# A change to a kernel

A Trainium2 kernel in Tile. Each change is traced through the code before it is run; then its result is given, and at the end why.

## The inputs

From the reference program:

~~~python
D_MODEL = 1024
BATCH = 1
SEQ = 1024
DEPTH = 2
DEC_BATCH = 8
DEC_SEQ = 8
PAST_LEN = 8192
PAGE_SIZE = 128
HEAD_DIM = 64
D_SB = D_MODEL // 2
SB_HEADS = D_SB // HEAD_DIM
D_RW = D_MODEL - D_SB
RW_HEADS = D_RW // HEAD_DIM
LORA_W = 64
LORA_A = 64
LORA_G = 128
P_RW = 3 * D_RW + LORA_W + LORA_A + LORA_G
P_AB = 3 * D_SB + P_RW
D_CONV = D_MODEL
CONV_W = 3
D_FF = -(-8 * D_MODEL // (3 * 256)) * 256
Q_BLOCK = 128
N_AB_LAYERS = (DEPTH + 1) // 2
N_CONV_LAYERS = DEPTH // 2
RMS_EPS = 1e-6
GN_EPS = 64e-5
SB_BIAS_INIT = -8.0
kernel_name = 'stickbreak_rwkv7_shortconv_hybrid_step'
~~~

The reference program's inputs, by name, type and shape:

~~~text
x_prompt: float32 [1, 1024, 1024]
x_sample: float32 [8, 8, 1024]
cache_k: float32 [1, 640, 128, 8, 64]
cache_v: float32 [1, 640, 128, 8, 64]
state_wkv: float32 [1, 8, 8, 64, 64]
state_shift: float32 [1, 8, 1792]
state_conv: float32 [1, 8, 2, 1024]
page_table: int32 [8, 64]
norm_mix: float32 [2, 1024]
norm_ffn: float32 [2, 1024]
w_in_ab: float32 [1, 1024, 3328]
q_norm: float32 [1, 64]
k_norm: float32 [1, 64]
sb_bias: float32 [1, 8]
mu_rw: float32 [1, 1792]
w0: float32 [1, 512]
w2: float32 [1, 64, 512]
a0: float32 [1, 512]
a2: float32 [1, 64, 512]
g2: float32 [1, 128, 512]
k_k: float32 [1, 512]
k_a: float32 [1, 512]
r_k: float32 [1, 8, 64]
lnx_w: float32 [1, 512]
lnx_b: float32 [1, 512]
w_out_ab: float32 [1, 1024, 1024]
w_in_c: float32 [1, 1024, 3072]
conv_w: float32 [1, 3, 1024]
w_out_c: float32 [1, 1024, 1024]
w_gate: float32 [2, 1024, 2816]
w_up: float32 [2, 1024, 2816]
w_down: float32 [2, 2816, 1024]
~~~

## The kernel

This version passes the check below. Parts that the changes do not touch are left out, as marked.

~~~python
from contextlib import ExitStack
import numpy as np
import concourse.bass as bass
import concourse.tile as tile
from concourse import mybir
F32 = mybir.dt.float32
F32R = mybir.dt.float32r
I32 = mybir.dt.int32
AF = mybir.ActivationFunctionType
ALU = mybir.AluOpType
AX = mybir.AxisListType
PSUM = bass.MemoryType.PSUM
DRAM = bass.MemoryType.DRAM
P = 128
D = 1024
KT = D // P
TP = 1024
NB = 8
DS = 8
TS = NB * DS
T = TP + TS
CH = [(0, 364), (364, 364), (728, 360)]
CW = 364
# ... lines 24 to 26 left out
NM = 14
P_RW = NM * P
NFF = 22
RMS_EPS = 1e-6
GN_EPS = 64e-5
DECAY = float(np.exp(np.float64(-0.5)))
NEG = -1.0e30
HALF = [(0, 512), (512, 576)]
# ... lines 35 to 40 stand in the diff
ROFF = {}
_o = 0
# ... lines 43 to 61 left out
    same = (h4[:, None] == h4[None, :]) & (q[:, None] == q[None, :])
# ... lines 63 to 66 left out
    b, tt = np.arange(NB), np.arange(TS)
    ok = ((g == 3)[:, None, None] & (tt[None, None, :] // DS == b[None, :, None])
          & ((tt % DS)[None, None, :] < q[:, None, None]))
# ... lines 70 to 80 left out
class Kern:
    def __init__(self, tc, I, O, stop=None):
        self.tc, self.nc, self.I, self.O = tc, tc.nc, I, O
        self.stop = stop
    def c(self, name):
        o, n = self.coff[name]
        if o < CKEEP:
            return self.consts[:, o:o + n]
        return self.consts2[:, o - CKEEP:o - CKEEP + n]
    def col(self, name, k):
        o = ROFF[name] + k
        return self.cols[:, o:o + 1]
    def split(self, hi, lo, src, eng=None):
        nc = self.nc
        nc.scalar.copy(hi, src)
        (eng or nc.vector).tensor_tensor(lo, src, hi.bitcast(F32), op=ALU.subtract)
    def load_w(self, pool, w, cols, tag, bufs, rbufs=2, eng=None):
        nc = self.nc
        k, n = w.shape[0] // P, len(cols) * P
        raw = pool.tile([P, k, n], F32, tag=tag + "r", name=tag + "r", bufs=rbufs)
        j = 0
        while j < len(cols):
            e = j + 1
            while e < len(cols) and cols[e] == cols[e - 1] + 1:
                e += 1
            nc.sync.dma_start(out=raw[:, :, j * P:e * P],
                              in_=w[:, cols[j] * P:(cols[j] + e - j) * P].rearrange("(k p) n -> p k n", p=P))
            j = e
        hi = pool.tile([P, k, n], F32R, tag=tag + "h", name=tag + "h", bufs=bufs)
        lo = pool.tile([P, k, n], F32R, tag=tag + "l", name=tag + "l", bufs=bufs)
        self.split(hi, lo, raw, eng)
        return hi, lo
    def mm3(self, out, st, mv, n, first=True, last=True):
# ... lines 114 to 120 left out
    def norm(self, x, gname, g0, hi, lo, wk, ps):
        nc = self.nc
        for c0, n in CH:
            sl = slice(c0, c0 + n)
            acc = wk.tile([P, CW], F32, tag="nacc", name="nacc")
            for k in range(KT):
                if k == 0:
                    nc.scalar.activation(acc[:, :n], x[:, k, sl], AF.Square)
                else:
                    sq = wk.tile([P, CW], F32, tag="nsq", name="nsq")
                    nc.scalar.activation(sq[:, :n], x[:, k, sl], AF.Square)
                    nc.vector.tensor_tensor(acc[:, :n], acc[:, :n], sq[:, :n], op=ALU.add)
            ms = ps.tile([P, 512], F32, tag="tr", name="ms")
            nc.tensor.matmul(ms[:, :n], self.c("mean"), acc[:, :n], start=True, stop=True)
            r = wk.tile([P, CW], F32, tag="nr", name="nr", bufs=1)
            t = wk.tile([P, CW], F32, tag="nt", name="nt", bufs=1)
            r, t = r[:, :n], t[:, :n]
            nc.scalar.activation(t, ms[:, :n], AF.Ln, bias=self.eps_rms)
            nc.scalar.activation(r, t, AF.Exp, scale=-0.5)
            nc.vector.tensor_tensor(t, r, r, op=ALU.mult)
            nc.vector.scalar_tensor_tensor(t, ms[:, :n], RMS_EPS, t, op0=ALU.add, op1=ALU.mult)
            nc.vector.tensor_scalar(t, t, -0.5, 1.5, op0=ALU.mult, op1=ALU.add)
            nc.vector.tensor_tensor(r, r, t, op=ALU.mult)
            for k in range(KT):
                h = wk.tile([P, CW], F32, tag="nh", name="nh")
                nc.vector.scalar_tensor_tensor(h[:, :n], x[:, k, sl], self.col(gname, g0 + k), r,
                                               op0=ALU.mult, op1=ALU.mult)
                self.split(hi[:, k, sl], lo[:, k, sl], h[:, :n],
                           nc.gpsimd if k % 2 else nc.vector)
    def setup(self, cp, cb, ps):
        nc, I = self.nc, self.I
# ... lines 152 to 173 left out
        pt = ps.tile([P, 512], F32, tag="tr", name="pt")
        nc.tensor.transpose(pt[:, :P], rows, self.c("ident"))
# ... lines 176 to 183 left out
        self.mhalf = cb.tile([P, 8], F32, name="mhalf")
# ... lines 185 to 204 left out
        for dst, ostep, istep, nm in ((self.kidx, 16, 1, "kp"), (self.vidx, 1, 4, "vp")):
            pg = cb.tile([P, NB * 16], I32, name=nm)
            for a in range(4):
                src = bass.AP(tensor=pt_d.tensor, offset=pt_d.offset + a * ostep,
# ... lines 209 to 219 stand in the diff
        self.d_bk = dp.tile([P, 4, NCH, P], F32, name="d_bk")
        self.d_vt = dp.tile([T, 512], F32, name="d_vt")
        self.d_bon = dp.tile([P, 4, T], F32, name="d_bon")
        self.d_sg = dp.tile([P, T], F32, name="d_sg")
        self.d_l = dp.tile([4, 2, NCH, 64, 64], F32, name="d_l")
        self.shT = cb.tile([P, NM, 1 + NB], F32, name="shT")
# ... lines 226 to 228 left out
        w_in = I["w_in_ab"][0]
        with ExitStack() as es:
            ps = es.enter_context(tc.tile_pool(name="psA", bufs=2, space=PSUM))
            hp = es.enter_context(tc.tile_pool(name="hA", bufs=1))
# ... lines 233 to 262 stand in the diff
            def work(n):
                for _ in range(n):
# ... lines 265 to 273 stand in the diff
                        acc = ps.tile([P, 512], F32, tag="mm", name="rwm", bufs=3)
                        self.mm3(acc[:, :n],
                                 lambda k: (wh[:, k, mm * P:(mm + 1) * P], wl[:, k, mm * P:(mm + 1) * P]),
                                 lambda k: (hi[:, k, c0:c0 + n], lo[:, k, c0:c0 + n]), KT)
# ... lines 278 to 287 left out
            for blk in range(6):
# ... lines 289 to 291 left out
                for i in [8] + list(range(8)):
# ... lines 293 to 298 left out
                    res = ev.tile([P, 256], F32, tag="res", name="res", bufs=3)[:n]
                    if part < 2:
                        sq = ev.tile([P, 256], F32, tag="sq", name="sq")
                        ss = ev.tile([P, 4], F32, tag="ss", name="ss")
# ... lines 303 to 308 left out
                        r3 = res.rearrange("p (h d) -> p h d", d=HD)
                        nc.vector.tensor_tensor(r3, a.rearrange("p (h d) -> p h d", d=HD),
                                                rr[:n].unsqueeze(2).to_broadcast([n, 4, HD]), op=ALU.mult)
                        gn = (self.qg, self.kg)[part]
# ... lines 313 to 320 stand in the diff
                        nc.sync.dma_start(out=oo[i * P:i * P + n, cs] if i < 8 else oo[:, cs], in_=res)
# ... lines 322 to 337 stand in the diff
        nc.scalar.activation(x, x, AF.Ln, bias=1.0)
# ... lines 339 to 351 stand in the diff
        self.rmask = ev.tile([P, HW], F32, name="rmask", bufs=1)
        nc.gpsimd.memset(self.rmask, 1.0)
        nc.gpsimd.memset(self.rmask[:, 0:512:64], 0.0)
        nc.gpsimd.memset(self.rmask[:, 512::DS], 0.0)
    def rw_mix(self, m, hf, raw, x):
        nc = self.nc
# ... lines 358 to 364 stand in the diff
        nc = self.nc
        self.lw = ev.tile([P, T], F32, name="lw", bufs=1)
        for hf in range(2):
            t0, nt = HALF[hf]
            self.rw_mix(12, hf, raw, self.lw[:, t0:t0 + nt])
        th = self.lw[0:64, :]
        nc.scalar.activation(th, th, AF.Exp, scale=2.0)
# ... lines 372 to 375 left out
        for hf in range(2):
# ... lines 377 to 384 left out
        ident = self.c("ident")
        pc = slice(pr * P, (pr + 1) * P)
        for hf in range(2):
# ... lines 388 to 409 left out
            RK = ev.tile([P, 9, P], F32, tag="RK", name="RK", bufs=1)
            BK = ev.tile([P, 9, P], F32, tag="BK", name="BK", bufs=1)
# ... lines 412 to 457 left out
                tr = ps.tile([P, 4, P], F32, tag="tr", name="trv")
# ... lines 459 to 466 left out
            LL = ev.tile([P, 9, 64], F32, tag="LL", name="LL", bufs=1)
# ... lines 468 to 478 left out
    def stick(self, pool, z, n, bias, init, mask=None, msl=None, tag="s", bufs_z=4, bufs_e=3, width=512):
        nc = self.nc
        zb = pool.tile([P, width], F32, tag=tag + "z", name=tag + "z", bufs=bufs_z)
        e = pool.tile([P, width], F32, tag=tag + "e", name=tag + "e", bufs=bufs_e)
        zz, ee = zb[:, :n], e[:, :n]
# ... lines 484 to 515 stand in the diff
            nc.gpsimd.memset(t, 0.0)
            self.qbd.append(t)
        self.osT = sp.tile([P, 4, TS], F32, name="osT", bufs=1)
# ... lines 519 to 522 left out
    def sample_scores(self, b, sp, ps, out):
        nc = self.nc
# ... lines 525 to 549 stand in the diff
                kT = sp.tile([P, 2048], F32, tag="kT", name="kT", bufs=2)
                nc.vector.transpose(kT, kr)
                kv = kT.rearrange("p (s c t) -> p c t s", s=4, c=16)
                for h, c in SCORES:
                    if True:
                        nc.tensor.matmul(
                            z[h // 4][(h % 4) * 32:(h % 4) * 32 + 32, jj * P:(jj + 1) * P],
                            qbd[:, 2 * h + c].rearrange("p q g -> p (q g)"), kv[:, 2 * h + c],
                            start=c == 0, stop=c == 1, tile_position=(0, (h % 4) * 32))
# ... lines 559 to 565 stand in the diff
            nc.vector.tensor_copy(tot[:, hg:hg + 1], st[hg])
        cps = ps.tile([P, 512], F32, tag="tr", name="cps")
        nc.tensor.matmul(cps[:, :2], self.c("negtri"), tot, start=True, stop=True)
        ncar = sp.tile([P, 2], F32, tag="ncar", name="ncar", bufs=2)
        nc.vector.tensor_copy(ncar, cps[:, :2])
        for hg in range(2):
            for pc in range(5):
# ... lines 573 to 581 stand in the diff
        wn = vp.tile([TS, 2, 32, 4], F32, tag="wn", name="wn", bufs=1)
        nc.vector.tensor_copy(wn.rearrange("p a c g -> p (a c g)"), tr[:TS, :256])
        for hg in range(2):
            nc.tensor.matmul(acc[hg * 32:(hg + 1) * 32, :], wn[:, hg, :, 3], self.vn[:, hg * 256:(hg + 1) * 256],
                             start=True, stop=False, tile_position=(0, hg * 32))
        for j4 in (3, 2, 1, 0):
            wt = vp.tile([P, 4, 2, 32, 4], F32, tag="wt", name="wt", bufs=2)
            for hg in range(2):
                tr = ps.tile([P, 4, P], F32, tag="tr", name="trw")
                for s in range(4):
                    nc.tensor.transpose(tr[:, s, :], w[hg][j4][:, s::4], self.c("ident"))
                dst = wt[:, :, hg].rearrange("p s c g -> p s (c g)")
                if hg:
                    nc.vector.tensor_copy(dst, tr)
# ... lines 596 to 602 stand in the diff
                    in_offset=bass.IndirectOffsetOnAxis(ap=self.vidx[:, ci:ci + 1], axis=0))
                for s in range(4):
                    for hg in range(2):
                        ct = (s % 2) * 2 + hg
                        o = s * 512 + hg * 256
                        nc.tensor.matmul(acc[ct * 32:(ct + 1) * 32, :], wt[:, s, hg, :, g], vr[:, o:o + 256],
                                         start=(j4 == 3 and g == 0 and s == 1), stop=(j4 == 0 and g == 3 and s >= 2),
                                         tile_position=(0, ct * 32))
                yield
        m = vp.tile([P, 256], F32, tag="vm", name="vm", bufs=1)
        nc.vector.tensor_tensor(m, acc, self.c("hmask"), op=ALU.mult)
        ops = ps.tile([P, 512], F32, tag="tr", name="ops")
        for k in range(4):
            nc.tensor.matmul(ops[:, k * 8:(k + 1) * 8], m[:, (k % 2) * P:(k % 2 + 1) * P],
                             self.c("sel")[:, (k // 2) * 8:(k // 2) * 8 + 8], start=True, stop=True)
        nc.vector.tensor_copy(self.osT[:, :, b * 8:(b + 1) * 8],
                              ops[:, :32].rearrange("p (k q) -> p k q", k=4))
    def sample_stream(self, sp, vp, ps):
        self.sample_setup(sp, ps)
        prev = None
# ... lines 623 to 629 stand in the diff
                if vs:
                    next(vs)
                yield
            for it in (ks, vs):
                if it:
                    for _ in it:
                        pass
            prev = cur
        self.nc.sync.dma_start(out=self.d_o[0:4, :, TP:].rearrange("k p t -> p k t"), in_=self.osT)
    def prompt_stream(self, pp, ps):
        nc = self.nc
# ... lines 641 to 661 stand in the diff
                init = [0.0, 0.0]
                k1 = L
                while k1 > 0:
                    k0 = max(0, k1 - 512)
                    n = k1 - k0
                    nb = n // P
                    diag = k1 == L
# ... lines 669 to 675 left out
                    for par in range(2):
# ... lines 677 to 683 stand in the diff
                            nc.tensor.transpose(tr[:, a * P:(a + 1) * P], w[:, a * P:(a + 1) * P], self.c("ident"))
                        wT = pp.tile([P, 512], F32, tag="wT", name="wT", bufs=4)
                        nc.scalar.copy(wT[:, :n], tr[:, :n])
                        wTs.append(wT)
                    for a in range(nb):
                        kb = k0 // P + a
                        for par in range(2):
                            rows = slice(par * HD, (par + 1) * HD)
                            nc.tensor.matmul(o[rows, :P], ops["v"][:, kb, rows], wTs[par][:, a * P:(a + 1) * P],
# ... lines 693 to 700 stand in the diff
        TF = TT.rearrange("p a b -> p (a b)")
        nc.gpsimd.memset(TF, 0.0)
        nc.gpsimd.memset(TF[:, ::w + 1], 1.0)
        tmp = rp.tile([P, 256], F32, tag="tmp", name="tmp")[:n]
        for s in range(w - 1):
            a, b = s + 1, w - 1 - s
            tv = tmp[:, :a * b].rearrange("p (a b) -> p a b", a=a)
# ... lines 708 to 713 stand in the diff
        for p2 in range(2):
            LT = rp.tile([P, 32, 32], F32, tag="LT", name="LT")
            pairs = [(p, par, hb) for p in (2 * p2, 2 * p2 + 1) for par in range(2) for hb in range(2)]
# ... lines 717 to 753 stand in the diff
                            continue
                        try:
                            yield next(g)
                        except StopIteration as e:
# ... lines 758 to 764 stand in the diff
            ops = yield from self.rwkv_operands(16, rp, ps, 1)
            y, _ = yield from self.rwkv_chunks(16, None, ops, rp, ps)
            yield from self.rwkv_post(16, y, rp, ps)
        es.close()
    U_ = (slice(0, 64), slice(64, 128))
    V_ = (slice(64, 128), slice(0, 64))
    def rwkv_operands(self, c0, rp, ps, nb):
        nc = self.nc
        smp = c0 == 16
        nch = 1 if smp else 2
        t0 = c0 * 64
# ... lines 776 to 787 stand in the diff
            for c in range(nch):
                nc.sync.dma_start(out=LL[U_[par], :, c], in_=self.d_l[:, par, c0 + c].rearrange("p s t -> s p t"))
        for par in range(2):
            for c in range(nch):
                nc.sync.dma_start(out=A[U_[par], :, c, par, :64], in_=self.d_rk[U_[par], :, c0 + c, :64])
                src = self.d_vt[t0 + c * 64:t0 + c * 64 + 64].rearrange("s (p a i) -> s p a i", p=4, a=2)
# ... lines 794 to 799 left out
        for par in range(2):
            u, o = U_[par], V_[par]
            mo = mk[o, :64].unsqueeze(1).to_broadcast([64, m2, 64])
            for p2 in range(2):
# ... lines 804 to 808 left out
                zz = z.rearrange("p a c t -> p (a c) t")
# ... lines 810 to 814 left out
                    ar, ao = ar.rearrange("p a c t -> p (a c) t"), ao.rearrange("p a c t -> p (a c) t")
# ... lines 816 to 822 stand in the diff
                for c in range(nch):
                    nc.tensor.transpose(tr[:, p, c, :], BK[:, 2 * p2 + p, c, :], self.c("ident"))
            nc.scalar.copy(BT[:, 2 * p2:2 * p2 + 2], tr)
# ... lines 826 to 851 left out
    def rwkv_chunks(self, c0, H0, ops, rp, ps):
        nc, O = self.nc, self.O
        RK, A, LL, UV, HH, BT = ops
        smp = c0 == 16
        nch = 1 if smp else 2
# ... lines 857 to 863 stand in the diff
            u = U_[par]
            if c0 == 0:
                nc.gpsimd.memset(HH[u, :, 0, par, :], 0.0)
# ... lines 867 to 869 left out
        for c in range(nch):
# ... lines 871 to 890 left out
            if not smp:
# ... lines 892 to 898 left out
                for par in range(2):
                    u = U_[par]
                    dst = HN[u] if c == nch - 1 else HH[u, :, c + 1, par, :]
                    nc.vector.tensor_tensor(dst, St[u], SP[u], op=ALU.add)
            yp = ps.tile([P, 4, 64], F32, tag="acc", name="yacc")
            for p in range(4):
                if not smp:
                    for u, par in ((U_[0], 0), (U_[1], 1)):
                        nc.tensor.matmul(yp[u, p], HH[u, p, c, par, :], RK[u, p, c, 64:], start=True, stop=False)
                for u, par in ((U_[0], 0), (U_[1], 1)):
                    nc.tensor.matmul(yp[u, p], UV[:, p, c, par, :], A[:, p, c, par, 64:], start=smp, stop=True)
# ... lines 910 to 918 left out
                tr = ps.tile([P, 512], F32, tag="tr", name="trS")
                nc.tensor.transpose(tr[:64, :P], HN[:, p], self.c("ident"))
# ... lines 921 to 925 left out
    def rwkv_post(self, c0, y, rp, ps):
        nc = self.nc
# ... lines 928 to 940 stand in the diff
        z = zt()
        nc.tensor.matmul(z, self.c("bones"), sq, start=True, stop=True)
        nc.scalar.activation(sq, z, AF.Ln, scale=1.0 / HD, bias=self.eps_gn)
        nc.scalar.activation(sq, sq, AF.Exp, scale=-0.5)
        nc.vector.tensor_tensor(y, y, sq, op=ALU.mult)
        for p in range(4):
            nc.scalar.activation(y[:, p], y[:, p], AF.Identity, scale=self.col("lnx_w", p), bias=self.col("lnx_b", p))
        nc.gpsimd.tensor_tensor(y, y, bon, op=ALU.add)
# ... lines 949 to 956 left out
        nc, I = self.nc, self.I
        ident = self.c("ident")
# ... lines 959 to 969 left out
                tr = ps.tile([P, 4, P], F32, tag="tr", name="trS0")
# ... lines 971 to 984 left out
    def rwkv_sf(self, rp, ps, zt, BT, UV, S0T):
        nc, O = self.nc, self.O
        ident = self.c("ident")
        bm = self.c("bmask").unsqueeze(2).to_broadcast([P, NB, 64])
        ws = O["wkv_sample"][0].rearrange("(e c) h i j -> e c h i j", c=2)
        for p in range(4):
# ... lines 991 to 1000 left out
            tr = ps.tile([P, 4, P], F32, tag="tr", name="trSf")
# ... lines 1002 to 1009 left out
            yield 1
    def phase_b(self, cb, dp):
        nc, tc = self.nc, self.tc
# ... lines 1013 to 1043 stand in the diff
            ms = slice(m * P, (m + 1) * P)
            for c0, n in CH:
                acc = ps.tile([P, 512], F32, tag="mm", name="dn", bufs=6)
# ... lines 1047 to 1049 left out
    def load_rows(self, wp, w, k0, nk, bufs):
        nc = self.nc
        out = []
        for k in range(k0, k0 + nk):
            raw = wp.tile([P, D], F32, tag="wr", name="drw", bufs=3)
# ... lines 1055 to 1061 left out
        nc, I = self.nc, self.I
# ... lines 1063 to 1084 left out
        nc, I, O = self.nc, self.I, self.O
        self.norm(xT, "norm_mix", KT, hi, lo, wk, ps)
        bst = wk.tile([P, KT, NB, 2], F32, tag="bst", name="bst", bufs=1)
        st = wk.tile([2 * NB, D], F32, tag="y", name="st16", bufs=1)
        nc.sync.dma_start(out=st, in_=I["state_conv"].rearrange("l b w d -> (l b w) d"))
        tr = ps.tile([P, 512], F32, tag="tr", name="trc")
        for m in range(KT):
            nc.tensor.transpose(tr[:, m * 16:(m + 1) * 16], st[:, m * P:(m + 1) * P], self.c("ident")[:16, :16])
# ... lines 1093 to 1143 left out
        for hf in range(2):
            tr = ps.tile([P, 512], F32, tag="tr", name="tru")
            for m in range(4):
                nc.tensor.transpose(tr[:18, m * P:(m + 1) * P], ub[:, hf * 4 + m, :], self.c("ident"))
# ... lines 1148 to 1150 left out
    def phase_c(self):
        nc, tc, I, O = self.nc, self.tc, self.I, self.O
        with ExitStack() as es:
            ps = es.enter_context(tc.tile_pool(name="psC", bufs=2, space=PSUM))
            hp = es.enter_context(tc.tile_pool(name="hC", bufs=1))
            xT = hp.tile([P, KT, T], F32, name="xT")
# ... lines 1157 to 1177 left out
                        tr = ps.tile([P, 512], F32, tag="tr", name="try")
# ... lines 1179 to 1188 left out
    def build(self):
        tc = self.tc
        with ExitStack() as es:
            dp = es.enter_context(tc.tile_pool(name="dram", bufs=1, space=DRAM))
            cp = es.enter_context(tc.tile_pool(name="const", bufs=1))
            with tc.tile_pool(name="constb", bufs=1) as cb:
# ... lines 1195 to 1208 left out
def kernel(**inputs):
# ... lines 1210 to 1214 left out
    arrays, I, O = {}, {}, {}
# ... lines 1216 to 1218 left out
    for key, a in arrays.items():
        I[key[3:-5]] = nc.dram_tensor(key, a.shape, _mybir.dt.from_np(a.dtype), kind="ExternalInput").ap()
    for name, shape in _OUTS:
        O[name] = nc.dram_tensor(f"out_{name}_dram", shape, F32, kind="ExternalOutput").ap()
# ... lines 1223 to 1226 left out
~~~

## The check

Each version is built for the chip and then run in the instruction-level simulator with its race detector on. The run must end, and the outputs must be finite and agree with the reference within bounds. A version can fail by a data race, a semaphore race, a deadlock, NaN or inf, wrong values, a read of memory that it has not written, or a refusal by the build. The simulator fills memory that was never written with NaN and refuses most reads of bytes that still belong to an earlier tile. Tile gives a tile its slot at its first write; tiles of one tag take their slots in the order in which the code first writes them, while other ready work may be reordered; a deadlock over slots is found when the kernel is built.

## Change 1, to the kernel above

~~~diff
--- before.py
+++ after.py
@@ -35,6 +35,7 @@
 HW = 576
 NCH = 17
 RATE = 1.3
+RAWS = 6
 SCORES = [(4 * hg + h4, c) for hg in range(2) for c in range(2) for h4 in range(4)]
 ROWS = [("w0", 4), ("a0", 4), ("k_k", 4), ("k_a", 4), ("r_k", 4), ("lnx_w", 4), ("lnx_b", 4),
         ("mu_rw", 14), ("norm_mix", 16), ("norm_ffn", 16), ("conv_w", 24)]
@@ -209,11 +210,45 @@
                               ap=[[0, 32], [NPG, NB], [istep, 16]])
                 nc.sync.dma_start(out=pg[a * 32:(a + 1) * 32, :].rearrange("p (b j) -> p b j", b=NB), in_=src)
             nc.vector.tensor_scalar(dst, pg, 32.0, pf, op0=ALU.mult, op1=ALU.add)
+    def x_tile(self, i, hi, lo, h0, ev, ps):
+        nc, I = self.nc, self.I
+        n = P if i < 8 else TS
+        xt = ev.tile([P, 1 + T], F32, tag="raw", name="xt", bufs=RAWS)[:, :D]
+        src = I["x_prompt"][0, i * P:(i + 1) * P, :] if i < 8 else I["x_sample"].rearrange("b t d -> (b t) d")
+        nc.sync.dma_start(out=xt[:n], in_=src)
+        xe = ev.tile([P, 1 + T], F32, tag="raw", name="xe", bufs=RAWS)[:, :D].rearrange("p (a b) -> p a b", a=8)
+        ss = ev.tile([P, 2], F32, tag="xs", name="xs", bufs=2)
+        nc.scalar.activation(xe[:n].rearrange("p a b -> p (a b)"), xt[:n], AF.Square, accum_out=ss[:n, 0:1])
+        nc.gpsimd.tensor_scalar(ss[:n, 0:1], ss[:n, 0:1], 1.0 / D, RMS_EPS, op0=ALU.mult, op1=ALU.add)
+        nc.gpsimd.tensor_tensor(ss[:n, 1:2], ss[:n, 0:1], self.mhalf[:n, :1], op=ALU.pow)
+        xn = ev.tile([P, 1 + T], F32, tag="raw", name="xn", bufs=RAWS)[:, :D]
+        nc.vector.tensor_scalar(xn[:n], xt[:n], ss[:n, 1:2], None, op0=ALU.mult)
+        for hf in range(2):
+            tr = ps.tile([P, 4, P], F32, tag="tr", name="trx")
+            for k in range(4):
+                kk = hf * 4 + k
+                nc.tensor.transpose(tr[:, k, :n], xn[:n, kk * P:(kk + 1) * P], self.c("ident")[:n, :n])
+            for k in range(4):
+                kk = hf * 4 + k
+                g = self.col("norm_mix", kk)
+                dst = hi[:, kk, h0:h0 + n]
+                nc.scalar.activation(dst, tr[:, k, :n], AF.Copy, scale=g)
+                nc.vector.scalar_tensor_tensor(lo[:, kk, h0:h0 + n], tr[:, k, :n], g, dst.bitcast(F32),
+                                               op0=ALU.mult, op1=ALU.subtract)
+        for hf in range(2):
+            tr = ps.tile([P, 4, P], F32, tag="tr", name="tro")
+            for k in range(4):
+                kk = hf * 4 + k
+                nc.tensor.transpose(tr[:, k, :n], xt[:n, kk * P:(kk + 1) * P], self.c("ident")[:n, :n])
+            nc.scalar.copy(xe[:, hf * 4:hf * 4 + 4, :n], tr[:, :, :n])
+        nc.sync.dma_start(out=self.d_x[:, :, i * P:i * P + n], in_=xe[:, :, :n])
     def phase_a(self, cb, dp):
         nc, tc, I, O = self.nc, self.tc, self.I, self.O
         self.d_x = dp.tile([P, KT, T], F32, name="d_x")
-        self.d_q = dp.tile([T, 512], F32, name="d_q")
-        self.d_k = dp.tile([T, 512], F32, name="d_k")
+        self.d_q = dp.tile([TS, 512], F32, name="d_q")
+        self.d_k = dp.tile([TS, 512], F32, name="d_k")
+        self.d_qT = dp.tile([4, P, TP], F32, name="d_qT")
+        self.d_kT = dp.tile([4, P, TP], F32, name="d_kT")
         self.d_v = dp.tile([T, 512], F32, name="d_v")
         self.d_o = dp.tile([KT, P, T], F32, name="d_o")
         self.d_rk = dp.tile([P, 4, NCH, P], F32, name="d_rk")
@@ -233,30 +268,10 @@
             hi = hp.tile([P, KT, T], F32R, name="h_hi")
             lo = hp.tile([P, KT, T], F32R, name="h_lo")
             wp = es.enter_context(tc.tile_pool(name="wA", bufs=2))
-            with ExitStack() as e2:
-                xp = e2.enter_context(tc.tile_pool(name="xA", bufs=1))
-                wk = e2.enter_context(tc.tile_pool(name="wkA", bufs=2))
-                xT = xp.tile([P, KT, T], F32, name="xT0")
-                for i in range(9):
-                    n = P if i < 8 else TS
-                    xt = wk.tile([P, D], F32, tag="xt", name="xt", bufs=3)
-                    src = (I["x_prompt"][0, i * P:(i + 1) * P, :] if i < 8
-                           else I["x_sample"].rearrange("b t d -> (b t) d"))
-                    nc.sync.dma_start(out=xt[:n], in_=src)
-                    for hf in range(2):
-                        tr = ps.tile([P, 4, P], F32, tag="tr", name="trx")
-                        for k in range(4):
-                            kk = hf * 4 + k
-                            nc.tensor.transpose(tr[:, k, :n], xt[:n, kk * P:(kk + 1) * P],
-                                                self.c("ident")[:n, :n])
-                        dst = xT[:, hf * 4:hf * 4 + 4, i * P:i * P + n]
-                        if hf:
-                            nc.scalar.copy(dst, tr[:, :, :n])
-                        else:
-                            nc.vector.tensor_copy(dst, tr[:, :, :n])
-                nc.sync.dma_start(out=self.d_x, in_=xT)
-                self.norm(xT, "norm_mix", 0, hi, lo, wk, ps)
             ev = es.enter_context(tc.tile_pool(name="evA", bufs=2))
+            W = self.load_w(wp, w_in, [24, 25], "w", 2)
+            for i in range(9):
+                self.x_tile(i, hi, lo, i * P, ev, ps)
             self.rw_setup(ev, ps)
             gens = []
             raws = {}
@@ -265,9 +280,9 @@
                     if gens and next(gens[0], None) is None:
                         gens.pop(0)
             for blk in ((12, 13), (0, 4), (8, 1), (5, 9), (2, 6), (10, 3), (7, 11)):
-                wh, wl = self.load_w(wp, w_in, [12 + m for m in blk], "w", 2)
+                wh, wl = W if blk[0] == 12 else self.load_w(wp, w_in, [12 + m for m in blk], "w", 2)
                 for mm, m in enumerate(blk):
-                    raw = ev.tile([P, 1 + T], F32, tag="raw", name="raw", bufs=4)
+                    raw = ev.tile([P, 1 + T], F32, tag="raw", name="raw", bufs=RAWS)
                     raws[m] = raw
                     nc.gpsimd.memset(raw[:, 0:1], 0.0)
                     for c0, n in CH:
@@ -313,8 +328,19 @@
                         nc.vector.tensor_tensor(r3, r3, gn[:n].unsqueeze(1).to_broadcast([n, 4, HD]), op=ALU.mult)
                     else:
                         nc.scalar.copy(res, a)
-                    dd = (self.d_q, self.d_k, self.d_v)[part]
-                    nc.sync.dma_start(out=dd[tok, cs], in_=res)
+                    if part == 2:
+                        nc.sync.dma_start(out=self.d_v[tok, cs], in_=res)
+                    elif i == 8:
+                        nc.sync.dma_start(out=(self.d_q, self.d_k)[part][:, cs], in_=res)
+                    else:
+                        tr = ps.tile([P, 512], F32, tag="tr", name="trq")
+                        for a2 in range(2):
+                            nc.tensor.transpose(tr[:, a2 * P:(a2 + 1) * P], res[:, a2 * P:(a2 + 1) * P],
+                                                self.c("ident"))
+                        rT = ev.tile([P, 2, P], F32, tag="rT", name="rT")
+                        nc.scalar.copy(rT.rearrange("p a t -> p (a t)"), tr[:, :256])
+                        nc.sync.dma_start(out=(self.d_qT, self.d_kT)[part][2 * half:2 * half + 2, :, tok]
+                                          .rearrange("a p t -> p a t"), in_=rT)
                     if part:
                         oo = O[("k_" if part == 1 else "v_") + ("prompt" if i < 8 else "sample")]
                         oo = oo.rearrange("l b t h d -> (l b t) (h d)")
@@ -322,16 +348,17 @@
                     work(1)
             while gens:
                 work(1)
-            sh = ev.tile([1 + NB, P_RW], F32, tag="s8", name="sh", bufs=1)
-            for a in range(4):
-                m0, m1 = a * 4, min(a * 4 + 4, NM)
-                tr = ps.tile([P, 512], F32, tag="tr", name="trs")
-                for m in range(m0, m1):
-                    nc.tensor.transpose(tr[:1 + NB, (m - m0) * P:(m - m0 + 1) * P], self.shT[:, m, :],
-                                        self.c("ident"))
-                nc.vector.tensor_copy(sh[:, m0 * P:m1 * P], tr[:1 + NB, :(m1 - m0) * P])
-            nc.sync.dma_start(out=O["shift_prompt"].rearrange("l b p -> (l b) p"), in_=sh[0:1, :])
-            nc.sync.dma_start(out=O["shift_sample"].rearrange("l b p -> (l b) p"), in_=sh[1:1 + NB, :])
+            sh = ev.tile([P, P], F32, tag="rT", name="sh")
+            ns = NM * (1 + NB)
+            tr = ps.tile([P, 512], F32, tag="tr", name="trs")
+            nc.tensor.transpose(tr[:ns, :P], self.shT.rearrange("p m b -> p (m b)"), self.c("ident"))
+            nc.vector.tensor_copy(sh[:ns], tr[:ns, :P])
+            dp_ = O["shift_prompt"].rearrange("l b (m p) -> m (l b) p", p=P)
+            ds_ = O["shift_sample"].rearrange("l b (m p) -> m (l b) p", p=P)
+            for m in range(NM):
+                r = m * (1 + NB)
+                nc.sync.dma_start(out=dp_[m], in_=sh[r:r + 1, :])
+                nc.sync.dma_start(out=ds_[m], in_=sh[r + 1:r + 1 + NB, :])
     def sigm(self, x):
         nc = self.nc
         nc.vector.tensor_scalar(x, x, 1.0e18, None, op0=ALU.min)
@@ -339,13 +366,12 @@
         nc.scalar.activation(x, x, AF.Exp, scale=-1.0)
     def rw_setup(self, ev, ps):
         nc, I = self.nc, self.I
-        s8 = ev.tile([1 + NB, P_RW], F32, tag="s8", name="s8", bufs=1)
-        nc.sync.dma_start(out=s8[:NB], in_=I["state_shift"].rearrange("l b p -> (l b) p"))
-        self.sT0 = ev.tile([P, NM, NB], F32, name="sT0", bufs=1)
+        s8 = ev.tile([P, P], F32, name="s8", bufs=1)
+        nc.sync.dma_start(out=s8[:NB * NM], in_=I["state_shift"].rearrange("l b (m p) -> (l b m) p", p=P))
+        self.sT0 = ev.tile([P, NB * NM], F32, name="sT0", bufs=1)
         tr = ps.tile([P, 512], F32, tag="tr", name="trsh")
-        for m in range(NM):
-            nc.tensor.transpose(tr[:, m * NB:(m + 1) * NB], s8[:NB, m * P:(m + 1) * P], self.c("ident")[:NB, :NB])
-        nc.vector.tensor_copy(self.sT0.rearrange("p a b -> p (a b)"), tr[:, :NM * NB])
+        nc.tensor.transpose(tr[:, :NB * NM], s8[:NB * NM], self.c("ident")[:NB * NM, :NB * NM])
+        nc.vector.tensor_copy(self.sT0, tr[:, :NB * NM])
         self.w2 = ev.tile([P, 512], F32, name="w2", bufs=1)
         nc.sync.dma_start(out=self.w2[0:64, :], in_=I["w2"][0])
         nc.sync.dma_start(out=self.w2[64:128, :], in_=I["a2"][0])
@@ -358,7 +384,7 @@
         t0, nt = HALF[hf]
         nc.vector.tensor_tensor(x, raw[:, t0:t0 + nt], raw[:, 1 + t0:1 + t0 + nt], op=ALU.subtract)
         if hf:
-            nc.vector.tensor_tensor(x[:, TP - t0::DS], self.sT0[:, m, :], raw[:, 1 + TP::DS], op=ALU.subtract)
+            nc.vector.tensor_tensor(x[:, TP - t0::DS], self.sT0[:, m::NM], raw[:, 1 + TP::DS], op=ALU.subtract)
         nc.vector.scalar_tensor_tensor(x, x, self.col("mu_rw", m), raw[:, 1 + t0:1 + t0 + nt],
                                        op0=ALU.mult, op1=ALU.add)
     def rw_lora(self, raw, ev):
@@ -484,32 +510,26 @@
         nc.scalar.activation(zz, z, AF.Identity, bias=bias)
         if mask is not None:
             nc.gpsimd.tensor_tensor(zb[:, msl], zb[:, msl], mask, op=ALU.add)
-        nc.vector.tensor_scalar(ee, zz, 40.0, None, op0=ALU.min)
-        nc.scalar.activation(ee, ee, AF.Exp)
+        nc.scalar.activation(ee, zz, AF.Abs)
+        nc.scalar.activation(ee, ee, AF.Exp, scale=-1.0)
         nc.scalar.activation(ee, ee, AF.Ln, bias=1.0)
-        nc.vector.tensor_tensor(ee, ee, zz, op=ALU.max)
-        s = pool.tile([P, width], F32, tag=tag + "c", name=tag + "c", bufs=bufs_e)
-        ss = s[:, :n]
-        nc.vector.tensor_tensor_scan(ss[:, ::-1], ee[:, ::-1], ee[:, ::-1], init, op0=ALU.add, op1=ALU.bypass)
-        nc.gpsimd.tensor_tensor(zz, zz, ss, op=ALU.subtract)
+        nc.vector.scalar_tensor_tensor(ee, zz, 0.0, ee, op0=ALU.max, op1=ALU.add)
+        nc.vector.tensor_tensor_scan(ee[:, ::-1], ee[:, ::-1], ee[:, ::-1], init, op0=ALU.add, op1=ALU.bypass)
+        nc.gpsimd.tensor_tensor(zz, zz, ee, op=ALU.subtract)
         first = pool.tile([P, 1], F32, tag=tag + "f", name=tag + "f", bufs=4)
-        nc.vector.tensor_copy(first, s[:, 0:1])
+        nc.vector.tensor_copy(first, e[:, 0:1])
         return zb, first
     def sample_setup(self, sp, ps):
         nc = self.nc
-        qkv = sp.tile([TS, 2, 512], F32, tag="kr", name="qkv", bufs=2)
+        qkv = sp.tile([P, 2048], F32, tag="kv", name="qkv", bufs=4)[:TS, :1024].rearrange("p (a c) -> p a c", a=2)
         for a, d in enumerate((self.d_q, self.d_k)):
-            nc.sync.dma_start(out=qkv[:, a, :], in_=d[TP:, :])
-        self.qT4 = sp.tile([P, 2, 16, 32], F32, name="qT4", bufs=1)
-        self.knT = sp.tile([P, 2, 16, 32], F32, name="knT", bufs=1)
+            nc.sync.dma_start(out=qkv[:, a, :], in_=d)
+        self.qkT = sp.tile([P, 2, 16, 32], F32, name="qkT", bufs=1)
         for hf in range(2):
-            for g in range(4):
-                nc.vector.transpose(self.qT4[g * 32:(g + 1) * 32, hf].rearrange("p c t -> p (c t)"),
-                                    qkv[hf * 32:(hf + 1) * 32, 0, :])
-            nc.vector.transpose(self.knT[96:128, hf].rearrange("p c t -> p (c t)"),
-                                qkv[hf * 32:(hf + 1) * 32, 1, :])
-        self.vn = sp.tile([TS, 512], F32, name="vn", bufs=1)
-        nc.sync.dma_start(out=self.vn, in_=self.d_v[TP:, :])
+            for a, g in ((0, 0), (1, 3)):
+                nc.vector.transpose(self.qkT[g * 32:(g + 1) * 32, hf].rearrange("p c t -> p (c t)"),
+                                    qkv[hf * 32:(hf + 1) * 32, a, :])
+        self.vn = None
         self.qbd = []
         for a in range(2):
             t = sp.tile([P, 16, 8, 4], F32, name=f"qbd{a}", bufs=1)
@@ -525,25 +545,25 @@
         qbd = self.qbd[b % 2]
         for g in range(4):
             nc.gpsimd.tensor_copy(qbd[g * 32:(g + 1) * 32, :, :, g],
-                                  self.qT4[g * 32:(g + 1) * 32, b // 4, :, (b % 4) * 8:(b % 4) * 8 + 8])
+                                  self.qkT[0:32, b // 4, :, (b % 4) * 8:(b % 4) * 8 + 8])
         st = [None, None]
         D_ = [[None] * 5 for _ in range(2)]
-        zn = [ps.tile([P, 512], F32, tag="z", name="zn") for _ in range(2)]
+        zn = [ps.tile([P, 512], F32, tag="zs", name="zn") for _ in range(2)]
         for h, c in SCORES:
             if True:
                 nc.tensor.matmul(zn[h // 4][(h % 4) * 32:(h % 4) * 32 + 32, :TS],
                                  qbd[96:128, 2 * h + c].rearrange("p q g -> p (q g)"),
-                                 self.knT[96:128, :, 2 * h + c, :], start=c == 0, stop=c == 1,
+                                 self.qkT[96:128, :, 2 * h + c, :], start=c == 0, stop=c == 1,
                                  tile_position=(96, (h % 4) * 32))
         for hg in range(2):
             D_[hg][4], st[hg] = self.stick(sp, zn[hg][:, :TS], TS, self.bias_s[:, hg:hg + 1], 0.0,
                                            mask=self.c("newmask")[:, b * TS:(b + 1) * TS],
-                                           msl=slice(0, TS), tag="n", bufs_z=4, width=TS)
+                                           msl=slice(0, TS), tag="n", bufs_z=4, bufs_e=2, width=TS)
         for pc in (3, 2, 1, 0):
-            z = [ps.tile([P, 512], F32, tag="z", name="zs") for _ in range(2)]
+            z = [ps.tile([P, 512], F32, tag="zs", name="zs") for _ in range(2)]
             for jj in (3, 2, 1, 0):
                 j = pc * 4 + jj
-                kr = sp.tile([P, 2048], F32, tag="kr", name="kr", bufs=2)
+                kr = sp.tile([P, 2048], F32, tag="kv", name="kr", bufs=4)
                 nc.gpsimd.indirect_dma_start(
                     out=kr, out_offset=None, in_=self.kview,
                     in_offset=bass.IndirectOffsetOnAxis(ap=self.kidx[:, b * 16 + j:b * 16 + j + 1], axis=0))
@@ -559,7 +579,7 @@
                 if jj == 0:
                     for hg in range(2):
                         D_[hg][pc], st[hg] = self.stick(sp, z[hg], 512, self.bias_s[:, hg:hg + 1],
-                                                        st[hg], tag="s", bufs_z=11, bufs_e=2)
+                                                        st[hg], tag="s", bufs_z=10, bufs_e=2)
                 yield
         tot = sp.tile([P, 2], F32, tag="tot", name="tot", bufs=2)
         for hg in range(2):
@@ -573,9 +593,12 @@
                 n = TS if pc == 4 else 512
                 nc.scalar.activation(D_[hg][pc][:, :n], D_[hg][pc][:, :n], AF.Exp, bias=ncar[:, hg:hg + 1])
         out.extend(D_)
-    def sample_values(self, b, w, vp, ps):
-        nc = self.nc
-        acc = ps.tile([P, 256], F32, tag="acc", name="vacc")
+    def sample_values(self, b, w, sp, vp, ps):
+        nc = self.nc
+        if self.vn is None:
+            self.vn = vp.tile([TS, 512], F32, name="vn", bufs=1)
+            nc.sync.dma_start(out=self.vn, in_=self.d_v[TP:, :])
+        acc = ps.tile([P, 256], F32, tag="sacc", name="vacc")
         tr = ps.tile([P, 512], F32, tag="tr", name="trn")
         for hg in range(2):
             nc.tensor.transpose(tr[:TS, hg * P:(hg + 1) * P], w[hg][4][:, :TS], self.c("ident"))
@@ -596,7 +619,7 @@
                 else:
                     nc.scalar.copy(dst, tr)
             for g in range(4):
-                vr = vp.tile([P, 2048], F32, tag="vr", name="vr", bufs=3)
+                vr = sp.tile([P, 2048], F32, tag="kv", name="vr", bufs=4)
                 ci = b * 16 + g * 4 + j4
                 nc.gpsimd.indirect_dma_start(
                     out=vr, out_offset=None, in_=self.vview,
@@ -623,7 +646,7 @@
         for b in range(NB + 1):
             cur = []
             ks = self.sample_scores(b, sp, ps, cur) if b < NB else None
-            vs = self.sample_values(b - 1, prev, vp, ps) if b else None
+            vs = self.sample_values(b - 1, prev, sp, vp, ps) if b else None
             for _ in range(16):
                 if ks:
                     next(ks)
@@ -641,21 +664,11 @@
         for pr in range(4):
             cs = slice(pr * P, (pr + 1) * P)
             ops = {}
-            for nm, src in (("q", self.d_q), ("k", self.d_k), ("v", self.d_v)):
-                t = pp.tile([P, 8, P], F32, tag="tk" + nm, name="tk" + nm, bufs=2 if nm == "v" else 1)
-                nc.sync.dma_start(out=t, in_=src[:TP, cs].rearrange("(i p) c -> p i c", p=P))
-                if nm == "v":
-                    ops["v"] = t
-                    continue
-                tt = pp.tile([P, TP], F32, tag="T" + nm, name="T" + nm, bufs=2)
-                for hf in range(2):
-                    tr = ps.tile([P, 4, P], F32, tag="tr", name="trq")
-                    for i in range(4):
-                        nc.tensor.transpose(tr[:, i, :], t[:, hf * 4 + i, :], self.c("ident"))
-                    nc.vector.tensor_copy(tt[:, hf * 512:(hf + 1) * 512], tr.rearrange("p a b -> p (a b)"))
-                ops[nm] = tt
-            oT = pp.tile([P, TP], F32, tag="oT", name="oT", bufs=1)
-            yield 1
+            for nm, src in (("q", self.d_qT), ("k", self.d_kT)):
+                ops[nm] = pp.tile([P, TP], F32, tag="T" + nm, name="T" + nm, bufs=2)
+                nc.sync.dma_start(out=ops[nm], in_=src[pr])
+            ops["v"] = pp.tile([P, 8, P], F32, tag="Tv", name="Tv", bufs=2)
+            nc.sync.dma_start(out=ops["v"], in_=self.d_v[:TP, cs].rearrange("(i p) c -> p i c", p=P))
             for i in range(8):
                 L = (i + 1) * P
                 o = ps.tile([P, 512], F32, tag="acc", name="oacc")
@@ -677,7 +690,7 @@
                         w, init[par] = self.stick(
                             pp, z[par][:, :n], n, self.bias_p[:, 2 * pr + par:2 * pr + par + 1], init[par],
                             mask=self.c("causal") if diag else None,
-                            msl=slice(n - P, n) if diag else None, tag="p", bufs_z=4, bufs_e=3)
+                            msl=slice(n - P, n) if diag else None, tag="p", bufs_z=4, bufs_e=4)
                         nc.scalar.activation(w[:, :n], w[:, :n], AF.Exp)
                         tr = ps.tile([P, 512], F32, tag="tr", name="trp")
                         for a in range(nb):
@@ -693,8 +706,9 @@
                                              start=(diag and a == 0), stop=(k0 == 0 and a == nb - 1))
                     k1 = k0
                     yield n / 256
-                nc.scalar.copy(oT[:, i * P:(i + 1) * P], o[:, :P])
-            nc.sync.dma_start(out=self.d_o[pr, :, :TP], in_=oT)
+                oT = pp.tile([P, P], F32, tag="oT", name="oT", bufs=2)
+                nc.scalar.copy(oT, o[:, :P])
+                nc.sync.dma_start(out=self.d_o[pr, :, i * P:(i + 1) * P], in_=oT)
     def tri_inverse(self, rp, LT, n, w):
         nc = self.nc
         TT = rp.tile([P, w, w], F32, tag="TT", name="TT")[:n]
@@ -708,6 +722,7 @@
             nc.vector.tensor_tensor(tv, TT[:, :a, s:s + 1].to_broadcast([n, a, b]),
                                     LT[:, s:s + 1, s + 1:].to_broadcast([n, a, b]), op=ALU.mult)
             nc.vector.tensor_tensor(TT[:, :a, s + 1:], TT[:, :a, s + 1:], tv, op=ALU.subtract)
+            yield
         return TT
     def rwkv_inverses(self, rp):
         nc = self.nc
@@ -717,37 +732,35 @@
             for i, (p, par, hb) in enumerate(pairs):
                 hs = slice(32 * hb, 32 * hb + 32)
                 nc.sync.dma_start(out=LT[16 * i:16 * i + 16], in_=self.d_l[p, par, :16, hs, hs])
-            TT = self.tri_inverse(rp, LT, P, 32)
+            TT = yield from self.tri_inverse(rp, LT, P, 32)
             for i, (p, par, hb) in enumerate(pairs):
                 hs = slice(32 * hb, 32 * hb + 32)
                 nc.sync.dma_start(out=self.d_l[p, par, :16, hs, hs], in_=TT[16 * i:16 * i + 16])
-            yield 1
         LT = rp.tile([64, DS, DS], F32, tag="LT", name="LTs")
         ds_ = [slice(DS * b, DS * b + DS) for b in range(NB)]
         for b in range(NB):
             nc.sync.dma_start(out=LT[8 * b:8 * b + 8],
                               in_=self.d_l.rearrange("p a c s t -> (p a) c s t")[:, 16, ds_[b], ds_[b]])
-        TT = self.tri_inverse(rp, LT, 64, DS)
+        TT = yield from self.tri_inverse(rp, LT, 64, DS)
         for b in range(NB):
             nc.sync.dma_start(out=self.d_l.rearrange("p a c s t -> (p a) c s t")[:, 16, ds_[b], ds_[b]],
                               in_=TT[8 * b:8 * b + 8])
-        yield 1
     def rwkv_stream(self, ps, mkpool):
         nc, I, O = self.nc, self.I, self.O
         es = ExitStack()
         with mkpool("rwI") as rp:
-            yield from self.rwkv_inverses(rp)
+            for _ in self.rwkv_inverses(rp):
+                yield 0.25
         gp = es.enter_context(mkpool("rwG"))
         self.g2 = gp.tile([P, 512], F32, name="g2")
         nc.sync.dma_start(out=self.g2, in_=I["g2"][0])
         with mkpool("rwP") as rp:
-            ops = yield from self.rwkv_operands(0, rp, ps, 2)
+            ops = yield from self.rwkv_operands(0, rp, ps, 1)
             post, HN = None, None
             for c0 in range(0, 16, 2):
                 ch = self.rwkv_chunks(c0, HN, ops, rp, ps)
-                nxt = self.rwkv_operands(c0 + 2, rp, ps, 2) if c0 < 14 else None
                 res = {}
-                live = [("c", ch), ("n", nxt), ("p", post)]
+                live = [("c", ch), ("p", post)]
                 while any(g for _, g in live):
                     for i, (nm, g) in enumerate(live):
                         if g is None:
@@ -758,7 +771,8 @@
                             res[nm] = e.value
                             live[i] = (nm, None)
                 y, HN = res["c"]
-                ops = res.get("n")
+                if c0 < 14:
+                    ops = yield from self.rwkv_operands(c0 + 2, rp, ps, 1)
                 post = self.rwkv_post(c0, y, rp, ps)
             yield from post
         with mkpool("rwS") as rp:
@@ -776,12 +790,12 @@
         U_, V_ = self.U_, self.V_
         def zt(shape=(P, 512)):
             return ps.tile(list(shape), F32, tag="z", name="zr")
-        RK = rp.tile([P, 4, 2, P], F32, tag="RK", name="RK", bufs=nb)[:, :, :nch]
-        BK = rp.tile([P, 4, 2, P], F32, tag="BK", name="BK", bufs=1)[:, :, :nch]
-        A = rp.tile([P, 4, 2, 2, P], F32, tag="A", name="A", bufs=nb)[:, :, :nch]
-        LL = rp.tile([P, 4, 2, 64], F32, tag="LL", name="LL", bufs=nb)[:, :, :nch]
-        UV = rp.tile([P, 4, 2, 2, 64], F32, tag="UV", name="UV", bufs=nb)[:, :, :nch]
-        HH = rp.tile([P, 4, 2, 2, 64], F32, tag="HH", name="HH", bufs=nb)[:, :, :nch]
+        RK = rp.tile([P, 4, nch, P], F32, tag="RK", name="RK", bufs=nb)
+        BK = rp.tile([P, 4, nch, P], F32, tag="BK", name="BK", bufs=1)
+        A = rp.tile([P, 4, nch, 2, P], F32, tag="A", name="A", bufs=nb)
+        LL = rp.tile([P, 4, nch, 64], F32, tag="LL", name="LL", bufs=nb)
+        UV = rp.tile([P, 4, nch, 2, 64], F32, tag="UV", name="UV", bufs=nb)
+        HH = rp.tile([P, 4, nch, 2, 64], F32, tag="HH", name="HH", bufs=nb)
         nc.sync.dma_start(out=BK, in_=self.d_bk[:, :, c0:c0 + nch])
         nc.sync.dma_start(out=RK, in_=self.d_rk[:, :, c0:c0 + nch])
         for par in range(2):
@@ -816,7 +830,7 @@
                 nc.vector.tensor_tensor(ar, zz[:, :, 64:], mr, op=ALU.mult)
                 nc.vector.tensor_tensor(ao, zz[o, :, :64], mo, op=ALU.mult)
             yield 0.5
-        BT = rp.tile([P, 4, 2, P], F32, tag="BT", name="BT", bufs=nb)[:, :, :nch]
+        BT = rp.tile([P, 4, nch, P], F32, tag="BT", name="BT", bufs=nb)
         for p2 in range(2):
             tr = ps.tile([P, 2, nch, P], F32, tag="tr", name="trb")
             for p in range(2):
@@ -857,7 +871,7 @@
         U_ = self.U_
         def zt(shape=(P, 512)):
             return ps.tile(list(shape), F32, tag="z", name="zc")
-        y = rp.tile([P, 4, P], F32, tag="y", name="y", bufs=1 if smp else 2)[:, :, :nch * 64]
+        y = rp.tile([P, 4, nch * 64], F32, tag="y", name="y", bufs=1 if smp else 2)
         if smp:
             S0T, y0 = self.rwkv_s0(rp, ps, zt, RK, A, HH)
         for par in range(2):
@@ -928,13 +942,13 @@
         t0, nt = c0 * 64, 64 if c0 == 16 else 128
         def zt():
             return ps.tile([P, 4, nt], F32, tag="z", name="zp")
-        bon = rp.tile([P, 4, P], F32, tag="bon", name="bon", bufs=1)[:, :, :nt]
+        bon = rp.tile([P, 4, nt], F32, tag="bon", name="bon", bufs=1)
         nc.sync.dma_start(out=bon, in_=self.d_bon[:, :, t0:t0 + nt])
         sg = rp.tile([P, P], F32, tag="sg", name="sg", bufs=1)[:, :nt]
         nc.sync.dma_start(out=sg, in_=self.d_sg[:, t0:t0 + nt])
         z = zt()
         nc.tensor.matmul(z, self.c("cent"), y, start=True, stop=True)
-        sq = rp.tile([P, 4, P], F32, tag="gsq", name="gsq", bufs=1)[:, :, :nt]
+        sq = rp.tile([P, 4, nt], F32, tag="gsq", name="gsq", bufs=1)
         nc.scalar.activation(sq, z, AF.Square)
         nc.vector.tensor_copy(y, z)
         yield 0.5
@@ -1013,31 +1027,26 @@
         with ExitStack() as es:
             ps = es.enter_context(tc.tile_pool(name="psB", bufs=2, space=PSUM))
             class PS:
-                B = {"z": 4, "tr": 2, "acc": 2}
+                B = {"z": 2, "zs": 2, "tr": 2, "acc": 1, "sacc": 1}
                 def tile(self_, shape, dt, tag, name):
                     return ps.tile(shape, dt, tag=tag, name=name, bufs=PS.B[tag])
             pss = PS()
-            sp = es.enter_context(tc.tile_pool(name="smp", bufs=1))
-            vp = es.enter_context(tc.tile_pool(name="smv", bufs=1))
-            samp = self.sample_stream(sp, vp, pss)
-            def others():
-                with tc.tile_pool(name="prm", bufs=1) as pp:
-                    yield from self.prompt_stream(pp, pss)
-                yield from self.rwkv_stream(pss, lambda n: tc.tile_pool(name=n, bufs=1))
-            oth = others()
-            tot = 4 + 4 * 18 + 3 + 9 * 7 + 4
-            rate = RATE * tot / (16 * (NB + 1))
-            budget, ok = 0.0, True
-            for _ in samp:
-                budget += rate
-                while ok and budget > 0:
-                    w = next(oth, None)
-                    if w is None:
-                        ok = False
-                    else:
-                        budget -= w
-            for _ in oth:
-                pass
+            sp = es.enter_context(tc.tile_pool(name="smp", bufs=1, side="right"))
+            vp = es.enter_context(tc.tile_pool(name="smv", bufs=1, side="right"))
+            pp = es.enter_context(tc.tile_pool(name="prm", bufs=1, side="left"))
+            streams = [(self.sample_stream(sp, vp, pss), 16 * (NB + 1), 1.0),
+                       (self.prompt_stream(pp, pss), 4 * 18, RATE),
+                       (self.rwkv_stream(pss, lambda n: tc.tile_pool(name=n, bufs=1, side="left")), 85, RATE)]
+            done = [0.0] * 3
+            live = [0, 1, 2]
+            while live:
+                i = min(live, key=lambda i: done[i])
+                g, tot, rate = streams[i]
+                try:
+                    w = next(g)
+                    done[i] += (1 if w is None else w) / tot / rate
+                except StopIteration:
+                    live.remove(i)
     def down(self, ps, xT, wts, act, nk):
         nc = self.nc
         for m in range(KT):
~~~

### Trace

**1. Hunks in order.**
- `RAWS = 6` is added.
- `x_tile` is new. It uses tag "raw" (6 slots) and "xs", PSUM "tr", `hi`/`lo` and `d_x`.
- `d_q`/`d_k` shrink to TS rows, and `d_qT`/`d_kT` [4,128,1024] are added.
- `phase_a` calls `x_tile` nine times, and the first weights load early as `W`.
- q/k blocks of the prompt are transposed on chip into `rT`.
- `sh` becomes one [126,128] transpose, and `s8`/`sT0` one [112,128] transpose.
- `stick` uses Abs/Exp/Ln and an in-place scan, and tag "c" goes.
- `sample_setup` makes `qkT`. Tag "kv" (4 slots) serves qkv, kr and vr. PSUM tags become "zs" and "sacc".
- `prompt_stream` loads transposed q/k, and `oT` is per block.
- The inverses yield per step.
- `rwkv_operands` runs with nb=1 and after the chunks. Tiles are exact-sized.
- `phase_b` runs three streams interleaved. PSUM is z 2, zs 2, tr 2, acc 1, sacc 1.

**2. x_tile.** For i=0, `xt` is loaded and Square fills `xe[:128]` with a sum in `ss[:,0]`. Then mean+eps is raised to -0.5 with `self.mhalf`, which `setup` allocates. For i=8, n=64: Square writes 64 rows, and `nc.scalar.copy(xe[:, hf * 4:hf * 4 + 4, :n], tr[:, :, :n])` then writes all 128 rows at 64 columns, exactly what the DMA reads. `hi` is Copy·g from PSUM, and `lo` is tr·g − hi, the same split as before. VectorE has one PSUM tensor input plus one in SBUF, within the one-PSUM-input limit that the Trainium skill's PSUM page gives. Three "raw" tiles per trip fit six slots.

**3. shift state.** Row b*14+m of `s8` becomes column b*14+m. `self.sT0[:, m::NM]` gives 8 columns, matching `x[:, 512::8]` of width 576. For `sh`, row m*9 is the prompt and m*9+1..m*9+8 the samples: 14*9=126 rows. The indices agree.

**4. q/k transposes.** Block a2 of `res` goes to `d_qT[2*half+a2]`, and `ops[nm]` loads `src[pr]`, channels pr*128 on. The definition of `half` is in left-out lines; consistency of `cs` with it cannot be read.

**5. stick.** Masked z = -1e30: Abs 1e30, exp(-1e30)=0, Ln(1)=0, max(z,0)=0, so softplus is 0. For z=50 the result is 50. The scan output has the very same access pattern as its inputs, so each element is read before it is replaced. `first` reads `e[:, 0:1]`, the running total. No NaN source is seen.

**6. qkT.** Partitions 0–31 hold q and 96–127 hold k. Each is written by the transposes before `qbd` and the `zn` matmuls read them. The GpSimd copy shifts partitions 0–31 to 32g. The Trainium skill does not say whether that shift is legal on GpSimd; a small build risk stays open.

**7. Sample slots.** Can tag "sz" with 10 slots lock? At trip 3 of batch b, values have transposed both j4=3 tiles (traced at trip 0), leaving 6 old plus 2 new = 8. At trip 7 it is 4+4. Ten are enough. In "kv", kr and vr alternate; a vr is freed by `sacc` matmuls whose `wt` comes from earlier work. No cycle there.

**8. PSUM.** 2+2+2+1+1 = 8 banks, a full fit.

**9. Sharing between prompt and rwkv.** Before, `others()` ran the rwkv stream after the prompt stream, so "acc" never had both owners. Now they interleave, with `"acc": 1`. Does `oacc` stay open across a yield? The prompt writes `o` in each chunk, then `k1 = k0`, `yield n / 256`, and only after the while loop `nc.scalar.copy(oT, o[:, :P])`. Yes. For i=0..3 there is one chunk, and after the yield only the copy is left: harmless. For i=4 (L=640) the order is chunk n=512, yield, chunk n=128, which needs new "z" tiles.

**10. What rwkv traces in that yield.** `yacc` takes "acc", so its first matmul waits for `oacc` to be copied out. Those matmuls read `RK`, `HH`, `UV` and `A`. After the last chunk of a pair comes `ops = yield from self.rwkv_operands(c0 + 2, rp, ps, 1)`. With `bufs=nb`=1, the new `RK` load needs the old RK's release, hence that `yacc`. The operands then take "z" tiles computed from the new tiles.

**11. The cycle.** Tiles of tag "z" are first written in code order, so the prompt's second-chunk z comes after the operand z. The operand z waits on RK's release, which waits on `yacc`, then on `oacc`'s copy, then on the prompt's second-chunk matmuls, then on the prompt's z. Reordering ready work cannot open it.

**12. Does the trace meet it?** Both streams have the same rate: 85 rwkv weight against 72 prompt weight. In prompt weight, the open gaps of each pr are [5,7], [7.5,9.5], [10.5,12.5], [14,16] of 18. Scaled by 1.18, each lasts about 2.4 rwkv weight, roughly 44% of the time. The inverses take 69·0.25 = 17.25. The old formula gave 7 per pair, so transitions fall near 23, 30, 37, 44, 51, 58 and 65. Open gaps lie near [27.1,29.5], [30.1,32.5], [33.7,36], [37.7,40.1], then [48.4,50.8], [51.4,53.7], [54.9,57.3], [59,61.4]. Chunk yields are in left-out lines, so exact positions are uncertain. Yet seven transitions against 44% coverage make a hit likely. A hit needs the last `yacc` and the operand z in one gap.

**13. Space.** Prompt about 49 KiB, sample about 82, values about 12 and rwP about 49 make some 192, plus constants that are left out; the total cannot be formed.

**14. Weighing.** Numerics and indices hold. The one structural fault is the single "acc" slot held by the prompt across a yield, beside single-buffered rwkv operands and a shared "z". It would be found when the kernel is built. Exact phase is not printed, so a lucky pass remains possible. The forecast is a deadlock over slots.

Verdict before the run: it deadlocks (chance of passing: 36 in 100).

### Result

The version deadlocked.

~~~text
DeadlockException: Deadlock detected!
Tile yacc_13242 (needed by I-13243, InstMatmult from kernel.py::921) is waiting for a slot of tag 'acc' of pool 'psB' (bufs=1); all of that tag's slots are held by oacc_13039.
Tile kr_14083 (needed by I-14086, InstDMACopy from kernel.py::567) is waiting for a slot of tag 'kv' of pool 'smp' (bufs=4); all of that tag's slots are held by vr_13660, vr_13714, vr_13799, vr_14013.
If the tiles on a line above must be live at the same time, raise bufs= for their tag or give some of them another tag.
  line 1232, in kernel: with _tile.TileContext(nc) as tc:
~~~

## Trying a fix

Steps 9 to 11 found this: `yacc_13242` waits for the single "acc" slot (bufs=1), held by `oacc_13039`, the accumulator that `prompt_stream` leaves open over `yield n / 256`. The "kv" line is likely a consequence of the stall. PSUM is full, so the yield must follow the copy.

~~~diff
--- before.py
+++ after.py
@@ -706,8 +706,8 @@
                                              start=(diag and a == 0), stop=(k0 == 0 and a == nb - 1))
                     k1 = k0
-                    yield n / 256
                 oT = pp.tile([P, P], F32, tag="oT", name="oT", bufs=2)
                 nc.scalar.copy(oT, o[:, :P])
                 nc.sync.dma_start(out=self.d_o[pr, :, i * P:(i + 1) * P], in_=oT)
+                yield L / 256
     def tri_inverse(self, rp, LT, n, w):
         nc = self.nc
~~~

Each `oacc` is now allocated, filled and copied with no other stream's code in between, so its release needs nothing written after a later `yacc`. The weights still add up to 72 and no bank or SBUF byte is added. In "kv" every `kr` and `vr` has its last use in its own trip. The risk left is a rwkv "z" or "acc" tile held over a yield in left-out lines, with only two "z" slots. A pass is likely. Chance of passing: 77 in 100.

The patched version passed the check.

The run confirms that the patched version builds and passes, though it was not run on a chip. The patch cures the fault for the check: `oacc` is copied before any `yield`. "so the yield must follow the copy" is too strong: full banks rule out another slot, not another arrangement of tags. It gives up interleaving inside rows of two chunks. The "kv" reading was an inference; the pass bears it out, since "kv" was not changed. The forecast on rwkv tiles was a guess at left-out lines.

## Why change 1 failed

The rule that decides the case is the check's stated one: tiles of one tag are first written in code order. Where the waiting stream has no spare slot, a slot held across a yield is therefore safe only if its release needs nothing that queues behind that stream's waiting work. Before the change, `others()` finished `prompt_stream` before `rwkv_stream` began, and "acc" had two slots, with the sample stream's `vacc` as the only owner beside the running one.

A second route back to `z` likely runs through `rwkv_post`, where `nc.tensor.matmul(z, self.c("cent"), y` needs the `y` that comes from `yacc`. The message prints neither route.

On a chip. The build stops while the instructions are being ordered, so no program exists and nothing reaches a chip.

The trace in hindsight. Steps 9 to 11 decided it, and step 9 holds: the single `acc` slot, held by `oacc` across a yield, has `yacc` as a second owner.

The recounts hold: 69 inverse yields give 17.25, each pair of heads weighs 18, the gaps cover 8 of 18, the banks total 8, and `sz` needs 8 of 10.

Steps 10 and 11 close the cycle through RK's release. The message lists no RK tile as waiting, so that leg is unconfirmed; `rwkv_post` is a second route the trace omitted. Step 7's kv check did not follow `wt` through the shared `tr`. Step 12's positions rest on unprinted yields, and step 13 leaves its total open because the constants are left out.

The patched version keeps those buffers, `half` and the GpSimd partition shift, so this check accepts them.

To carry over. When streams that ran one after another are interleaved, check every tag they share: a tile that one stream holds across a yield, with no spare slot for the other, can deadlock the build if its release needs a tile queued behind the other's waiting work.
